# Staging ring for the early modulation-weight tiles in a two-layer diffusion trunk with PEER experts

A Trainium2 kernel in raw Bass, reviewed for correctness before it was run.

## The reference

~~~python
import math
import jax, jax.numpy as jnp
from jax import lax
import numpy as np
D_MODEL = 1024
BATCH = 1
SEQ = 128
DEPTH = 2
DEC_BATCH = 1
DEC_SEQ = 256
PAST_LEN = 128
GRID_W = 64
Q_BLOCK = 128
ROPE_BASE = 10000.0
NORM_EPS = 1e-6
DIFF_HEADS = 4
DIFF_QK_DIM = 32
DIFF_V_DIM = 2 * DIFF_QK_DIM
MLA_HEADS = 4
MLA_Q_RANK = 256
MLA_KV_RANK = 128
MLA_NOPE_DIM = 64
MLA_ROPE_DIM = 32
MLA_V_DIM = 64
GQA_HEADS = 8
GQA_KV_HEADS = 2
GQA_HEAD_DIM = 64
GQA_GROUP = GQA_HEADS // GQA_KV_HEADS
MIX_WIDTH = DIFF_HEADS * DIFF_V_DIM + MLA_HEADS * MLA_V_DIM + GQA_HEADS * GQA_HEAD_DIM
IN_SIZES = (DIFF_HEADS * 2 * DIFF_QK_DIM, DIFF_HEADS * 2 * DIFF_QK_DIM, DIFF_HEADS * DIFF_V_DIM,
            MLA_Q_RANK, MLA_KV_RANK, MLA_ROPE_DIM,
            GQA_HEADS * GQA_HEAD_DIM, GQA_KV_HEADS * GQA_HEAD_DIM, GQA_KV_HEADS * GQA_HEAD_DIM)
IN_WIDTH = (3 * DIFF_HEADS * 2 * DIFF_QK_DIM - DIFF_HEADS * 2 * DIFF_QK_DIM + DIFF_HEADS * DIFF_V_DIM
            + MLA_Q_RANK + MLA_KV_RANK + MLA_ROPE_DIM
            + GQA_HEADS * GQA_HEAD_DIM + 2 * GQA_KV_HEADS * GQA_HEAD_DIM)
PEER_HEADS = 8
PEER_N_KEYS = 128
PEER_N_EXPERTS = PEER_N_KEYS * PEER_N_KEYS
PEER_KEY_DIM = 256
PEER_TOPK = 16
PEER_BLOCK = 128
kernel_name = "hybrid_diffusion_peer_trunk_step"
def layer_norm(x, g=None, b=None):
    xf = x.astype(jnp.float32)
    mu = xf.mean(-1, keepdims=True)
    var = jnp.square(xf - mu).mean(-1, keepdims=True)
    y = (xf - mu) * lax.rsqrt(var + NORM_EPS)
    if g is not None:
        y = y * g.astype(jnp.float32) + b.astype(jnp.float32)
    return y.astype(x.dtype)
def rms_norm(x, g):
    xf = x.astype(jnp.float32)
    y = xf * lax.rsqrt(jnp.mean(xf * xf, -1, keepdims=True) + NORM_EPS) * g.astype(jnp.float32)
    return y.astype(x.dtype)
def axial_rope(rows, rot_dim):
    t = jnp.arange(rows * GRID_W)
    row = (t // GRID_W).astype(jnp.float32)
    col = (t % GRID_W).astype(jnp.float32)
    n_freq = rot_dim // 4
    inv = ROPE_BASE ** (-jnp.arange(n_freq, dtype=jnp.float32) / n_freq)
    ang = jnp.concatenate([row[:, None] * inv, col[:, None] * inv], axis=-1)
    return jnp.cos(ang), jnp.sin(ang)
def apply_rope(x, cs):
    cos, sin = cs
    half = x.shape[-1] // 2
    shape = (1, cos.shape[0]) + (1,) * (x.ndim - 3) + (half,)
    c = cos.reshape(shape)
    s = sin.reshape(shape)
    x1, x2 = x[..., :half], x[..., half:]
    return jnp.concatenate([x1 * c - x2 * s, x1 * s + x2 * c], axis=-1).astype(x.dtype)
def sweep_queries(fn, *qs):
    B, S = qs[0].shape[:2]
    nb = S // Q_BLOCK
    blocks = tuple(jnp.moveaxis(q.reshape((B, nb, Q_BLOCK) + q.shape[2:]), 1, 0) for q in qs)
    out = lax.map(lambda blk: fn(*blk), blocks)
    out = jnp.moveaxis(out, 0, 1)
    return out.reshape((B, S) + out.shape[3:])
def mixers(h, rope, ctx, lp, lambda_init):
    B, S, _ = h.shape
    proj = h @ lp['w_in']
    offs, acc = [], 0
    for sz in IN_SIZES[:-1]:
        acc += sz
        offs.append(acc)
    a_q, a_k, a_v, m_cq, m_ckv, m_kr, g_q, g_k, g_v = jnp.split(proj, offs, axis=-1)
    a_q = a_q.reshape(B, S, DIFF_HEADS, 2, DIFF_QK_DIM)
    a_k = a_k.reshape(B, S, DIFF_HEADS, 2, DIFF_QK_DIM)
    a_v = a_v.reshape(B, S, DIFF_HEADS, DIFF_V_DIM)
    q_mla = (rms_norm(m_cq, lp['mla_q_norm_g']) @ lp['mla_w_uq']).reshape(
        B, S, MLA_HEADS, MLA_NOPE_DIM + MLA_ROPE_DIM)
    q_nope, q_rope = q_mla[..., :MLA_NOPE_DIM], q_mla[..., MLA_NOPE_DIM:]
    m_ckv = rms_norm(m_ckv, lp['mla_kv_norm_g'])
    g_q = rms_norm(g_q.reshape(B, S, GQA_HEADS, GQA_HEAD_DIM), lp['gqa_q_norm_g'])
    g_k = rms_norm(g_k.reshape(B, S, GQA_KV_HEADS, GQA_HEAD_DIM), lp['gqa_k_norm_g'])
    g_v = g_v.reshape(B, S, GQA_KV_HEADS, GQA_HEAD_DIM)
    own_ctx = (a_k, a_v, m_ckv, m_kr, g_k, g_v)
    if ctx is None:
        keys = own_ctx
    else:
        rope_diff, rope_mla, rope_gqa = rope
        a_q = apply_rope(a_q, rope_diff)
        q_rope = apply_rope(q_rope, rope_mla)
        g_q = apply_rope(g_q, rope_gqa)
        own = (apply_rope(a_k, rope_diff), a_v, m_ckv, apply_rope(m_kr, rope_mla),
               apply_rope(g_k, rope_gqa), g_v)
        keys = tuple(jnp.concatenate([o, cc], axis=1) for o, cc in zip(own, ctx))
    k_a, v_a, ckv_all, kr_all, k_g, v_g = keys
    K = k_a.shape[1]
    dl = lp['diff_lambda'].astype(jnp.float32)
    lam = jnp.exp(jnp.sum(dl[0] * dl[1])) - jnp.exp(jnp.sum(dl[2] * dl[3])) + lambda_init
    scale_a = DIFF_QK_DIM ** -0.5
    def diff_block(qb):
        s = jnp.einsum('bqhcd,bkhcd->bhcqk', qb, k_a).astype(jnp.float32) * scale_a
        p = jax.nn.softmax(s, axis=-1)
        p = p[:, :, 0] - lam * p[:, :, 1]
        return jnp.einsum('bhqk,bkhe->bqhe', p.astype(v_a.dtype), v_a)
    out_a = sweep_queries(diff_block, a_q)
    out_a = (rms_norm(out_a, lp['diff_subln_g']) * (1.0 - lambda_init)).reshape(B, S, DIFF_HEADS * DIFF_V_DIM)
    kv = (ckv_all @ lp['mla_w_ukv']).reshape(B, K, MLA_HEADS, MLA_NOPE_DIM + MLA_V_DIM)
    k_nope, v_m = kv[..., :MLA_NOPE_DIM], kv[..., MLA_NOPE_DIM:]
    scale_b = (MLA_NOPE_DIM + MLA_ROPE_DIM) ** -0.5
    def mla_block(qn, qr):
        s = (jnp.einsum('bqhd,bkhd->bhqk', qn, k_nope)
             + jnp.einsum('bqhr,bkr->bhqk', qr, kr_all)).astype(jnp.float32) * scale_b
        p = jax.nn.softmax(s, axis=-1)
        return jnp.einsum('bhqk,bkhe->bqhe', p.astype(v_m.dtype), v_m)
    out_b = sweep_queries(mla_block, q_nope, q_rope).reshape(B, S, MLA_HEADS * MLA_V_DIM)
    scale_c = GQA_HEAD_DIM ** -0.5
    g_q = g_q.reshape(B, S, GQA_KV_HEADS, GQA_GROUP, GQA_HEAD_DIM)
    def gqa_block(qb):
        s = jnp.einsum('bqhgd,bkhd->bhgqk', qb, k_g).astype(jnp.float32) * scale_c
        p = jax.nn.softmax(s, axis=-1)
        return jnp.einsum('bhgqk,bkhd->bqhgd', p.astype(v_g.dtype), v_g)
    out_c = sweep_queries(gqa_block, g_q).reshape(B, S, GQA_HEADS * GQA_HEAD_DIM)
    mix = jnp.concatenate([out_a, out_b, out_c], axis=-1) @ lp['w_out']
    return mix, own_ctx
def peer_ffn(h, wq, keys, u_tab, v_tab):
    B, S, D = h.shape
    half = PEER_KEY_DIM // 2
    q = (h @ wq).reshape(B, S, PEER_HEADS, 2, half)
    s = jnp.einsum('bshcd,hckd->bshck', q, keys).astype(jnp.float32)
    s_top, i_top = lax.top_k(s, PEER_TOPK)
    cand = (s_top[..., 0, :, None] + s_top[..., 1, None, :]).reshape(B, S, PEER_HEADS, PEER_TOPK * PEER_TOPK)
    best_s, best_i = lax.top_k(cand, PEER_TOPK)
    e1 = jnp.take_along_axis(i_top[..., 0, :], best_i // PEER_TOPK, axis=-1)
    e2 = jnp.take_along_axis(i_top[..., 1, :], best_i % PEER_TOPK, axis=-1)
    experts = e1 * PEER_N_KEYS + e2
    gates = jax.nn.softmax(best_s, axis=-1).astype(h.dtype)
    nb = (B * S) // PEER_BLOCK
    xf = h.reshape(nb, PEER_BLOCK, D)
    ef = experts.reshape(nb, PEER_BLOCK, PEER_HEADS * PEER_TOPK)
    gf = gates.reshape(nb, PEER_BLOCK, PEER_HEADS * PEER_TOPK)
    def block(args):
        xb, eb, gb = args
        u = jnp.take(u_tab, eb, axis=0)
        act = jax.nn.gelu(jnp.einsum('td,tkd->tk', xb, u))
        return jnp.einsum('tk,tkd->td', gb * act, jnp.take(v_tab, eb, axis=0))
    return lax.map(block, (xf, ef, gf)).reshape(B, S, D)
def trunk_layer(x, cond, rope, ctx, lp, lambda_init, alpha):
    mod = jax.nn.silu(cond) @ lp['w_mod'] + lp['b_mod']
    sh1, sc1, g1, sh2, sc2, g2 = jnp.split(mod[:, None, :], 6, axis=-1)
    h = layer_norm(x) * (1.0 + sc1) + sh1
    mix, own_ctx = mixers(h, rope, ctx, lp, lambda_init)
    x = layer_norm(alpha * x + g1 * mix, lp['ln1_g'], lp['ln1_b'])
    h = layer_norm(x) * (1.0 + sc2) + sh2
    ff = peer_ffn(h, lp['peer_wq'], lp['peer_keys'], lp['peer_u'], lp['peer_v'])
    x = layer_norm(alpha * x + g2 * ff, lp['ln2_g'], lp['ln2_b'])
    return x, own_ctx
def setup_inputs(seed: int = 0) -> dict:
    key = jax.random.key(seed)
    ks = jax.random.split(key, 40)
    def nrm(k, shape, scale):
        return jax.random.normal(k, shape, jnp.float32) * scale
    out_scale = (8 * DEPTH) ** -0.25
    L, T, Bd = DEPTH, PAST_LEN, DEC_BATCH
    return {
        'x_prompt': nrm(ks[0], (BATCH, SEQ, D_MODEL), 1.0),
        'x_sample': nrm(ks[1], (DEC_BATCH, DEC_SEQ, D_MODEL), 1.0),
        'c': nrm(ks[2], (DEC_BATCH, D_MODEL), 1.0),
        'cache_diff_k': nrm(ks[3], (Bd, L, T, DIFF_HEADS, 2, DIFF_QK_DIM), 1.0),
        'cache_diff_v': nrm(ks[4], (Bd, L, T, DIFF_HEADS, DIFF_V_DIM), 1.0),
        'cache_mla_ckv': nrm(ks[5], (Bd, L, T, MLA_KV_RANK), 1.0),
        'cache_mla_krope': nrm(ks[6], (Bd, L, T, MLA_ROPE_DIM), 1.0),
        'cache_gqa_k': nrm(ks[7], (Bd, L, T, GQA_KV_HEADS, GQA_HEAD_DIM), 1.0),
        'cache_gqa_v': nrm(ks[8], (Bd, L, T, GQA_KV_HEADS, GQA_HEAD_DIM), 1.0),
        'c_ctx': nrm(ks[9], (D_MODEL,), 1.0),
        'w_mod': nrm(ks[10], (L, D_MODEL, 6 * D_MODEL), 0.5 * D_MODEL ** -0.5),
        'b_mod': nrm(ks[11], (L, 6 * D_MODEL), 0.02),
        'w_in': nrm(ks[12], (L, D_MODEL, IN_WIDTH), D_MODEL ** -0.5),
        'diff_lambda': nrm(ks[13], (L, 4, DIFF_QK_DIM), 0.1),
        'diff_subln_g': 1.0 + nrm(ks[14], (L, DIFF_V_DIM), 0.02),
        'mla_q_norm_g': 1.0 + nrm(ks[15], (L, MLA_Q_RANK), 0.02),
        'mla_kv_norm_g': 1.0 + nrm(ks[16], (L, MLA_KV_RANK), 0.02),
        'mla_w_uq': nrm(ks[17], (L, MLA_Q_RANK, MLA_HEADS * (MLA_NOPE_DIM + MLA_ROPE_DIM)), MLA_Q_RANK ** -0.5),
        'mla_w_ukv': nrm(ks[18], (L, MLA_KV_RANK, MLA_HEADS * (MLA_NOPE_DIM + MLA_V_DIM)), MLA_KV_RANK ** -0.5),
        'gqa_q_norm_g': 1.0 + nrm(ks[19], (L, GQA_HEAD_DIM), 0.02),
        'gqa_k_norm_g': 1.0 + nrm(ks[20], (L, GQA_HEAD_DIM), 0.02),
        'w_out': nrm(ks[21], (L, MIX_WIDTH, D_MODEL), MIX_WIDTH ** -0.5 * out_scale),
        'ln1_g': 1.0 + nrm(ks[22], (L, D_MODEL), 0.02),
        'ln1_b': nrm(ks[23], (L, D_MODEL), 0.02),
        'ln2_g': 1.0 + nrm(ks[24], (L, D_MODEL), 0.02),
        'ln2_b': nrm(ks[25], (L, D_MODEL), 0.02),
        'peer_wq': nrm(ks[26], (L, D_MODEL, PEER_HEADS * PEER_KEY_DIM), D_MODEL ** -0.5),
        'peer_keys': nrm(ks[27], (L, PEER_HEADS, 2, PEER_N_KEYS, PEER_KEY_DIM // 2), (PEER_KEY_DIM // 2) ** -0.5),
        'peer_u': nrm(ks[28], (L, PEER_N_EXPERTS, D_MODEL), D_MODEL ** -0.5),
        'peer_v': nrm(ks[29], (L, PEER_N_EXPERTS, D_MODEL), out_scale),
    }
def reference(x_prompt, x_sample, c, cache_diff_k, cache_diff_v, cache_mla_ckv, cache_mla_krope,
              cache_gqa_k, cache_gqa_v, c_ctx, w_mod, b_mod, w_in, diff_lambda, diff_subln_g,
              mla_q_norm_g, mla_kv_norm_g, mla_w_uq, mla_w_ukv, gqa_q_norm_g, gqa_k_norm_g, w_out,
              ln1_g, ln1_b, ln2_g, ln2_b, peer_wq, peer_keys, peer_u, peer_v):
    alpha = (2 * DEPTH) ** 0.25
    rows = x_sample.shape[1] // GRID_W
    rope = (axial_rope(rows, DIFF_QK_DIM), axial_rope(rows, MLA_ROPE_DIM), axial_rope(rows, GQA_HEAD_DIM))
    ctx_cond = c_ctx[None, :]
    yp, ys = x_prompt, x_sample
    new = [[], [], [], [], [], []]
    for l in range(DEPTH):
        lp = dict(w_mod=w_mod[l], b_mod=b_mod[l], w_in=w_in[l], diff_lambda=diff_lambda[l],
                  diff_subln_g=diff_subln_g[l], mla_q_norm_g=mla_q_norm_g[l], mla_kv_norm_g=mla_kv_norm_g[l],
                  mla_w_uq=mla_w_uq[l], mla_w_ukv=mla_w_ukv[l], gqa_q_norm_g=gqa_q_norm_g[l],
                  gqa_k_norm_g=gqa_k_norm_g[l], w_out=w_out[l], ln1_g=ln1_g[l], ln1_b=ln1_b[l],
                  ln2_g=ln2_g[l], ln2_b=ln2_b[l], peer_wq=peer_wq[l], peer_keys=peer_keys[l],
                  peer_u=peer_u[l], peer_v=peer_v[l])
        lambda_init = 0.8 - 0.6 * math.exp(-0.3 * l)
        yp, ctx_l = trunk_layer(yp, ctx_cond, None, None, lp, lambda_init, alpha)
        for lst, t in zip(new, ctx_l):
            lst.append(t)
        cached = (cache_diff_k[:, l], cache_diff_v[:, l], cache_mla_ckv[:, l], cache_mla_krope[:, l],
                  cache_gqa_k[:, l], cache_gqa_v[:, l])
        ys, _ = trunk_layer(ys, c, rope, cached, lp, lambda_init, alpha)
    new_diff_k = jnp.stack(new[0], axis=1)
    new_diff_v = jnp.stack(new[1], axis=1)
    new_mla_ckv = jnp.stack(new[2], axis=1)
    new_mla_krope = jnp.stack(new[3], axis=1)
    new_gqa_k = jnp.stack(new[4], axis=1)
    new_gqa_v = jnp.stack(new[5], axis=1)
    return (yp, ys, new_diff_k, new_diff_v, new_mla_ckv, new_mla_krope, new_gqa_k, new_gqa_v)
_drawn_inputs = setup_inputs
def setup_inputs(seed=0):
    import zlib
    import numpy as np
    out = dict(_drawn_inputs(seed))
    spreads = {}
    factors = {'cache_diff_k': 3.25,
     'cache_diff_v': 2.993,
     'cache_mla_ckv': 8.0,
     'cache_mla_krope': 8.0,
     'cache_gqa_k': 7.944,
     'cache_gqa_v': 6.623,
     'diff_lambda': 8.0,
     'diff_subln_g': 8.0,
     'mla_q_norm_g': 8.0,
     'mla_kv_norm_g': 2.738,
     'mla_w_uq': 4.944,
     'gqa_q_norm_g': 8.0,
     'gqa_k_norm_g': 8.459}
    for name, (base, spread) in spreads.items():
        noise = np.random.default_rng([zlib.crc32(name.encode()), seed]).standard_normal(out[name].shape)
        drawn = base * np.exp(spread * noise) if base else spread * noise
        out[name] = __import__('jax').numpy.asarray(drawn.astype(out[name].dtype))
    for name, factor in factors.items():
        out[name] = (out[name] * factor).astype(out[name].dtype)
    return out
~~~

## The kernel before

This version failed with a data race:

~~~text
RaceCondition: Single-core race (core 0)
WRITE(wide) without proper synchronization with prior op WRITE(wide) that updates mod_landed8 to 16, but this WRITE only waited on mod_landed8 >= 0. The prior op is SDMA packets on SWDGE queue 0 (qPoolDynamic) engines 0,1,2,3,4,5,6,7,8,9,10,11,12,13,14,15 (#8 on engine 0).
Prior Instruction I-330 :  PL DMACopy out=[dt.float32@wide_set+2048:[[4096, 128], [1, 2048]]] in=[dt.float32@in_w_mod_set+2097152:[[2048, 128], [1, 2048]]] queue=qPoolDynamic mode=Copy oob_is_err=True cce_op=AluOpType.bypass single_packet=False ant_dge_precooked=False  update:S[mod_landed8]+=16
Current Instruction I-14894 : DVE TensorScalarPtr wait:S[v_seq]>=33 out=[dt.float32@wide_set+1952:[[4096, 128], [1, 1024]]] in=[dt.float32@x_set+1024:[[3072, 128], [1, 1024]], dt.float32@small_set+28:[[64, 128], [1, 1]], dt.float32@small_set+30:[[64, 128], [1, 1]]] op0=AluOpType.subtract reverse0=False op1=AluOpType.mult reverse1=False apply_transpose=False is_tensor_scalar_addr=False is_scalar_tensor_tensor=False is_tensor_tensor_scan=False negate_second_output=False  update:S[v_seq]++1
~~~

Parts that the change does not touch are left out, as marked.

~~~python
import itertools
import math
from contextlib import ExitStack
import concourse.bass as bass
from concourse import mybir
F32 = mybir.dt.float32
I32 = mybir.dt.int32
U32 = mybir.dt.uint32
ALU = mybir.AluOpType
ACT = mybir.ActivationFunctionType
X = mybir.AxisListType.X
P = 128
D = 1024
KT = D // P
L = 2
PAST = 128
GRID_W = 64
EPS = 1e-6
ALPHA = (2 * L) ** 0.25
N_EXP = 128 * 128
TOPK = 16
R_HEADS = 8
SLOTS = R_HEADS * TOPK
AQ, AK, AV, CQ, CKV, KR, GQ, GK, GV, WIN = 0, 256, 512, 768, 1024, 1152, 1184, 1696, 1824, 1952
CA_K, CA_V, CA_CKV, CA_KR, CA_GK, CA_GV, CA_N = 0, 256, 512, 640, 672, 800, 928
G_Q, G_K, G_SUB, G_KV, G_CQ, G_N = 0, 64, 128, 192, 320, 576
WT = 2048 + 256
IN_T = 8
IN_C = WIN // IN_T
OUT_T = 4
WQ_T = 8
MOD_T = 4
UQ_N = 384
UKV_N = 512
MATS = 20
SCALE = [32 ** -0.5] * 8 + [96 ** -0.5] * 4 + [64 ** -0.5] * 8
RING = 17
WRING = 3
HALF = SLOTS // 2
PART = SLOTS // 4
TOKS = P // PART
STRIP = PART * PART // TOKS
GELU_C = (2 / math.pi) ** 0.5
BLOCKS = {"P": (0,), "S": (1, 2)}
KEYS = {"P": 1, "S": 3}
KV = 3840
AREA = KV + 4224
def lambda_init(l):
    return 0.8 - 0.6 * math.exp(-0.3 * l)
COST = {"mod": 2.8, "madd": 1.3, "cols": 1.5, "ln1": 5.5, "h_t": 2.5, "win": 6.8, "prep": (1.2, 7, 2.6, 3), "k_t": 2, "q_t": 4, "q_rope": 1.5,
        "qm_t": 1, "cache_t": 2, "kv_mla": 5, "heads": 2, "mix": 1, "wout": 3.6, "ln_x": (2.5, 5.2, 1.3, 1.3), "row": 0.5,
        "ln_h": 5.2, "route": 1.5, "topk": 4.7, "pick": (4.4, 6.5, 4.4, 6.5), "fin": (1.3, 6.5, 1.3, 1.3), "idx_t": 1}
def cost_of(x):
    c = COST[x[0]]
    c = c[x[4]] if type(c) is tuple else c
    return c / len(win_pieces(x[1], x[2])) if x[0] == "win" else c
PREP_PIECES = {"P": 2, "S": 4}
HEAD_TURNS = 3
SOON = 3
WIN_ORDER = (3, 4, 5, 6, 7, 0, 1, 2)
def ln1_steps(l, s, b):
    return [("ln1", l, s, b, 0), ("h_t", l, s, b, 0)]
def win_pieces(l, s):
    return range(2) if (l, s) == (1, "S") else (len(BLOCKS[s]),)
def win_steps(l, s):
    if (l, s) == (1, "S"):
        return soon_steps(l, s)
    out = []
    for n in WIN_ORDER:
        out += [("win", l, s, n, j) for j in win_pieces(l, s)]
        if n == 4:
            out += [("prep", l, s, b, 0) for b in BLOCKS[s]]
        if n == 7:
            out += [("prep", l, s, b, i) for b in BLOCKS[s] for i in range(1, max(PREP_PIECES[s] - 1, 2))]
    if s == "S":
        out += [("prep", l, s, b, 3) for b in BLOCKS[s]]
    return out
def soon_steps(l, s):
    def tiles(*places):
        return [("win", l, s, WIN_ORDER[i], j) for i in places for j in win_pieces(l, s)]
    def preps(*pieces):
        return [("prep", l, s, b, i) for i in pieces for b in BLOCKS[s]]
    out = [("win", l, s, WIN_ORDER[i], 1) for i in range(SOON)] + tiles(3)
    return out + preps(0) + tiles(4, 5) + preps(1) + tiles(6, 7) + preps(2, 3)
def key_steps(l, s):
    out = [("k_t", l, s, b, 0) for b in BLOCKS[s]]
    if s == "S":
        out += [("cache_t", l, s, 0, 0)]
    return out + [("kv_mla", l, s, 0, 0)]
def block_steps(l, s, b):
    out = [("q_t", l, s, b, 0), ("q_rope", l, s, b, 0), ("qm_t", l, s, b, 0)]
    out += [("heads", l, s, b, i) for i in range(MATS + HEAD_TURNS)]
    out += [("mix", l, s, b, 0), ("h_t", l, s, b, 1)]
    out += [("wout", l, s, b, n) for n in range(OUT_T)]
    out += [("ln_x", l, s, b, i) for i in range(4)] + [("ln_h", l, s, b, 0), ("h_t", l, s, b, 2)]
    for n in range(WQ_T + 1):
        out += [("route", l, s, b, n)]
        if n >= 2:
            out += [("topk", l, s, b, n - 2)]
        if n - 2 == R_HEADS // 2 - 1:
            out += [("pick", l, s, b, i) for i in (0, 1)]
        if n == WQ_T - 1:
            out += [("idx_t", l, s, b, 0)]
    return out + [("topk", l, s, b, R_HEADS - 1)] + [("pick", l, s, b, i) for i in (2, 3)] + [("idx_t", l, s, b, 1)]
def mod_steps(l, rows_=range(6)):
    return [("mod", l, "", row, c) for row in rows_ for c in range(MOD_T)]
def fill(steps, fillers, after):
    out, todo, due = [], list(fillers), 0
    for x in steps:
        out.append(x)
        due += after.get(x[0], 0)
        out += todo[:int(due)]
        todo, due = todo[int(due):], due % 1
    return out + todo
BEHIND = 4
LEAD = PART + 2 * BEHIND
BLEND = "u" * LEAD + ("vvvv" + "uuuu") * ((SLOTS - LEAD) // 4) + "v" * (SLOTS - (SLOTS - LEAD))
H_BACK = 96
PACE = {"u": 0.5, "v": 1.0}
def weave(l, b, side, beside=()):
    side = with_rows(side) + [("row", l, "", b, gate_row(l, b))]
    out = []
    cost, done = sum(cost_of(x) for x in side if x not in beside), 0
    count = {"u": 0, "v": 0}
    acts_due = []
    ahead = [0.0] + list(itertools.accumulate(PACE[kind] for kind in BLEND[4:]))
    def gathers_to(n):
        while sum(count.values()) < n:
            at = sum(count.values())
            kind = BLEND[at]
            k = count[kind]
            run = len(BLEND[at:n]) - len(BLEND[at:n].lstrip(kind))
            if kind == "v":
                run = -(-run // 4) * 4
            run = min(run, k // PART * PART + PART - k)
            if kind == "u" and acts_due:
                run = min(run, acts_due[0] - k)
            out.append((kind, l, "", b, (k, run)))
            count[kind] += run
            if acts_due and (count["u"] == acts_due[0] or kind == "v" and count["u"] == SLOTS):
                out.append(("act", l, "", b, acts_due.pop() // PART - 1))
            if kind == "u" and count[kind] % PART == 0:
                out.append(("gelu", l, "", b, count[kind] // PART - 1))
                acts_due.append(count[kind] + BEHIND)
    gathers_to(4)
    for x in side:
        out.append(x)
        done += 0 if x in beside else cost_of(x)
        gathers_to(4 + sum(w <= ahead[-1] * done / cost + 1e-6 for w in ahead[1:]))
    gathers_to(2 * SLOTS)
    return out
def fins(l, b):
    return [("fin", l, "", b, i) for i in range(4)]
def early_mod(x):
    return x[0] == "mod" and (x[1] == 0 or x[3] < 4)
def plan():
    p, s1, s2 = ln1_steps(0, "P", 0), ln1_steps(0, "S", 1), ln1_steps(0, "S", 2)
    win = win_steps(0, "P")
    first = mod_steps(0, (1, 0))
    steps = [("cond", 0, "", 0, 0)] + first[:2] + p[:1] + first[2:] + [("madd", 0, "", 0, 0), ("cols", 0, "", 0, 0)] + p[1:]
    steps += win[:1] + s1[:1] + win[1:2] + s2[:1] + win[2:]
    prompt = key_steps(0, "P") + block_steps(0, "P", 0)
    mix, norm = prompt.index(("mix", 0, "P", 0, 0)), prompt.index(("ln_h", 0, "P", 0, 0))
    cut = prompt.index(("pick", 0, "P", 0, 1)) + 1
    project = prompt.index(("wout", 0, "P", 0, OUT_T - 1)) + 1
    rest = mod_steps(0, (5,)) + mod_steps(1, range(4))
    steps += fill(prompt[:mix], mod_steps(0, (2,)) + [("madd", 0, "", 0, 1)] + mod_steps(0, (3, 4)) + rest[:2],
                  {"k_t": 1, "kv_mla": 1, "q_t": 1, "qm_t": 2, "heads": 0.45})
    steps += prompt[mix:project] + [("madd", 0, "", 0, 2), ("cols", 0, "", 0, 1)]
    steps += with_rows(fill(prompt[project:norm], s1[1:] + s2[1:] + rest[2:4], {"ln_x": 1.5}))
    steps += fill(prompt[norm:cut], rest[4:] + [("madd", 0, "", 0, 3), ("cols", 1, "", 0, 0)], {"route": 1, "topk": 0.5, "pick": 4})
    sample = win_steps(0, "S")
    project = [x for x in sample if x[0] == "win"]
    search = fill(prompt[cut:], project, {"topk": 1, "pick": 2})
    steps += weave(0, 0, search + [x for x in sample if x[0] != "win"] + key_steps(0, "S") + block_steps(0, "S", 1), project)
    steps += weave(0, 1, fins(0, 0) + block_steps(0, "S", 2) + mod_steps(1, (4, 5)) + [("cols", 1, "", 0, 1)])
    steps += weave(0, 2, fins(0, 1) + ln1_steps(1, "P", 0) + win_steps(1, "P") + ln1_steps(1, "S", 1) + key_steps(1, "P") + block_steps(1, "P", 0))
    soon = [("win", 1, "S", n, 0) for n in WIN_ORDER[:SOON]]
    steps += weave(1, 0, fins(0, 2)[:1] + soon + fins(0, 2)[1:] + ln1_steps(1, "S", 2) + win_steps(1, "S") + key_steps(1, "S")
                   + block_steps(1, "S", 1), soon)
    steps += weave(1, 1, fins(1, 0) + block_steps(1, "S", 2))
    steps += weave(1, 2, fins(1, 1)) + with_rows(fins(1, 2))
    return with_h(steps)
def with_h(steps):
    for i in range(3 * L):
        l, b = divmod(i, 3)
        at = next(j for j, x in enumerate(steps) if x[0] == "h_t" and x[1] == l and x[3:] == (b, 2))
        if i > 0:
            was = divmod(i - 1, 3)
            at = max(at, next(j for j, x in enumerate(steps) if x[0] == "v" and (x[1], x[3]) == was and x[4][0] >= H_BACK))
        assert at < steps.index(("u", l, "", b, (0, 4)))
        steps = steps[:at + 1] + [("h_b", l, "", b, 0)] + steps[at + 1:]
    return steps
def gate_row(l, b):
    return 16 * l + 10 + int(b > 0)
def rows_wanted(x):
    kind, l, s, b, e = x
    st = {"P": 0, "S": 1}.get(s, int(b > 0))
    return tuple(16 * l + (2 * r + st if r < 6 else 6 + r) for r in
                 {("ln_x", 0): (2,), ("ln_x", 2): (6,), ("ln_x", 3): (7,), ("fin", 2): (8,), ("fin", 3): (9,)}.get((kind, e), ()))
def with_rows(steps):
    return [y for x in steps for y in [("row", x[1], "", 0, j) for j in rows_wanted(x)] + [x]]
STEPS = plan()
MODS = [x for x in STEPS if x[0] == "mod"]
for at, step in enumerate(STEPS):
    assert step[0] != "row" or all(STEPS.index(y) < at for y in MODS if y[1] == step[4] // 16 and y[3] == step[4] % 16 // 2)
EARLY = sum(early_mod(x) for x in MODS)
SUMS = sum(x[0] == "madd" for x in STEPS)
MOD_RING = RING // 2
assert all(early_mod(x) for x in MODS[:EARLY])
def route_banks(e, mm):
    return (mm + 1, mm) if e == 1 else (mm, mm + (e < WQ_T))
def banks_used(x):
    kind, l, s, i, e = x
    if early_mod(x):
        return 0, 0
    if kind == "heads":
        return int(e < MATS), int(2 <= e < MATS + 2)
    if kind == "route":
        return (e < WQ_T) + (e > 0), 0
    return {"idx_t": (0, 1), "act": (0, 1), "cond": (0, 1), "mod": (1, 0), "cols": (1, 0), "row": (2, 0), "h_t": (0, 2), "k_t": (0, 2), "q_t": (1, 2), "qm_t": (0, 1),
            "cache_t": (0, 2), "kv_mla": (4 + KEYS.get(s, 0), 0), "win": (1, 0), "wout": (1, 0)}.get(kind, (0, 0))
def walk():
    mm = t = slot = 0
    for x in STEPS:
        yield x, mm, t, slot
        a, b = banks_used(x)
        mm, t = mm + a, t + b
        if x[0] in "uv":
            slot += x[4][1]
GATHERS = [(x[0], (3 * x[1] + x[3]) * SLOTS + x[4][0] + i) for x in STEPS if x[0] in "uv" for i in range(x[4][1])]
def column(i):
    return i // PART * PART + i % 4 * (PART // 4) + i % PART // 4
def spare_slot(what, first):
    kind, l, i = what
    if l > 0 or first > STEPS.index(("topk", 0, "P", 0, R_HEADS - 1)):
        return None
    if kind == "win" and i in WIN_ORDER[3:5]:
        return WRING + WIN_ORDER.index(i) - 3
    if kind == "wq" and i in (3, 7):
        return WRING + 2
    return None
def load_plan():
    at = list(enumerate(STEPS))
    steps_at = {x: i for i, x in at}
    tiles = []
    for i, (kind, l, s, b, e) in at:
        if kind == "mod" and not early_mod((kind, l, s, b, e)):
            tiles.append([("mod", l, MOD_T * b + e), i, i])
        if kind == "win" and e == win_pieces(l, s)[0]:
            tiles.append([("win", l, b), i, steps_at[kind, l, s, b, win_pieces(l, s)[-1]]])
        if kind == "kv_mla":
            tiles.append([("ukv", l, 0), i, i])
        if kind == "q_t":
            tiles.append([("uq", l, 0), i, i])
        if kind == "wout":
            tiles.append([("wout", l, e), i, i])
        if kind == "route" and e < WQ_T:
            tiles.append([("wq", l, e), i, i + 1])
        if kind == "route" and e > 0:
            next(y for y in reversed(tiles) if y[0] == ("wq", l, e - 1))[2] = i
    out = []
    ring, turns, used = 0, {}, {}
    for n, tile in enumerate(tiles):
        what, first, last = tile
        slot = spare_slot(what, first)
        if slot is None:
            slot, ring = ring % WRING, ring + 1
        turns[slot] = turns.get(slot, 0) + 1
        issue = 0
        if slot in used:
            issue = used[slot] + 1
        elif slot == WRING + 2:
            issue = STEPS.index(("wout", 0, "P", 0, 0)) + 1
        used[slot] = last
        tile += [slot, turns[slot], issue - 1]
        assert issue <= first, (what, issue, first)
        out.append((issue, first, "tile", n, what))
    for l in range(L):
        ends = [i for i, x in at if x[0] == "heads" and x[1] == l - 1 and x[3] == 2]
        out.append((max(ends) + 2 if ends else 0, max(ends) + 3 if ends else len(STEPS), "cache", l, ("cache", l)))
    return sorted(out, key=lambda x: (x[0], x[1])), tiles
def trunk_program(nc, t_in, t_out):
    with ExitStack() as ctx:
        def sb(name, shape, dt=F32):
            return ctx.enter_context(nc.sbuf_tensor(name, shape, dt))
        def ps(name, shape):
            return ctx.enter_context(nc.psum_tensor(name, shape, F32))
        def sem(name):
            return ctx.enter_context(nc.semaphore(name))
        expert = sb("expert", [P, RING, D])
        wt = sb("wt", [P, WRING, WT])
        x = sb("x", [P, 3, D])
        hT = sb("hT", [P, KT, 3 * P])
        wide = sb("wide", [P, 4096])
        tok = sb("tok", [P, D])
        tmp = sb("tmp", [P, 1280])
        area = sb("area", [P, AREA])
        cache = sb("cache", [P, CA_N])
        ident = sb("ident", [P, P])
        iota = sb("iota", [P, TOPK])
        rope = sb("rope", [P, 2, 192])
        gain = sb("gain", [P, L, G_N])
        neglam = sb("neglam", [P, L])
        small = sb("small", [P, 64])
        newton = sb("newton", [P, 24])
        neg_max = sb("neg_max", [P, MATS])
        row_sum = sb("row_sum", [P, MATS])
        csp = sb("csp", [P, KT, 62])
        mods = sb("mods", [P, D])
        mod_t = sb("mod_t", [P, L, 2, KT, 4])
        sel = sb("sel", [P, 32])
        plus = sb("plus", [P, 8])
        i16 = sb("i16", [P, 16, TOPK], U32)
        bi = sb("bi", [P, R_HEADS, TOPK], U32)
        bit = sb("bit", [P, SLOTS], U32)
        eidx = sb("eidx", [P, 2, SLOTS], I32)
        gate = sb("gate", [P, 2, SLOTS])
        eidx_t = sb("eidx_t", [P, 2, P], I32)
        dots = sb("dots", [P, SLOTS])
        acts = sb("acts", [P, 2, TOKS, PART])
        gelu = sb("gelu", [P, 2, PART])
        strip = sb("strip", [P, 2, 4, STRIP])
        acc = ps("acc", [P, D])
        mm2 = ps("mmb", [P, D])
        mmb = [mm2[:, 512 * i:512 * (i + 1)] for i in range(2)]
        hb = ps("hb", [P, D])
        trb = ps("trb", [P, 512])
        ob = ps("ob", [P, 512])
        def cut(t, at, shape):
            n = int(math.prod(shape))
            v = t[:, at:at + n]
            if len(shape) == 2:
                v = v.rearrange("p (a b) -> p a b", b=shape[1])
            if len(shape) == 3:
                v = v.rearrange("p (a b c) -> p a b c", b=shape[1], c=shape[2])
            return v
        def proj(b):
            j = max(b - 1, 0)
            return wide[:, j * WIN:(j + 1) * WIN]
        def part(l, b):
            return (3 * l + b) % 2
        def views(first, last, *shapes):
            out, at = [], first
            for shape in shapes:
                out.append(cut(area, at, shape))
                at += int(math.prod(shape))
            assert at <= last, (at, last)
            return out
        kdT, kgT, kmT, ckvT, vm = views(0, KV, (2, 384), (384,), (4, 384), (384,), (3, 256))
        qdT, qgT, qmT, qm, cqT, E, ET, od = views(KV, AREA, (2, P), (4, P), (4, P), (UQ_N,), (2, P), (2, 384), (2, 384),
                                                  (512,))
        qT, rs, rep, cand, cand2, eq, v16, i16f, best, bf, e1 = views(
            KV, AREA, (2, 2, P), (2, 2, P), (2, P), (16, 16), (256,), (4, TOPK, 16), (16, TOPK), (R_HEADS, 2, TOPK),
            (R_HEADS, TOPK), (SLOTS,), (SLOTS,))
        e1_each = cut(area, KV + 3712, (TOKS * SLOTS,))
        e2 = cand2[:, 0:SLOTS]
        dlam = cut(area, 0, (L, P))
        cond_rows = area[0:2 * KT, L * P:L * P + P]
        cond_e = area[0:2 * KT, L * P + P:L * P + 2 * P]
        t1, t2 = tmp[:, 0:640], tmp[:, 640:1280]
        tile_slots = [wt[:, i, :] for i in range(WRING)] + [area[:, KV + i * WIN:KV + (i + 1) * WIN] for i in range(2)]
        tile_slots += [area[:, 0:WT]]
        first_norm = {1: wide[:, WIN:WIN + D], 2: wide[:, WIN + D:WIN + 2 * D]}
        def mod_place(k):
            if k <= MOD_RING:
                return k, 1
            return (k - 1 - MOD_RING) % MOD_RING, (k - 1 - MOD_RING) // MOD_RING + 2
        def mod_slot(k):
            i = mod_place(k)[0]
            if i == MOD_RING:
                return wide[:, 2048:4096]
            return expert[:, 2 * i:2 * i + 2, :].rearrange("p a d -> p (a d)")
        const_in = sem("const_in")
        cache_in = sem("cache_in")
        w_in_slot = [sem(f"w_in_slot{i}") for i in range(WRING + 3)]
        cond_in = sem("cond_in")
        mods_zero = sem("mods_zero")
        mods_in = sem("mods_in")
        mod_full = sem("mod_full")
        mod_added = sem("mod_added")
        mod_landed = [sem(f"mod_landed{i}") for i in range(MOD_RING + 1)]
        first_ready = sem("first_ready")
        mods_summed = sem("mods_summed")
        xp_in = sem("xp_in")
        x_in = sem("x_in")
        mm_full = sem("mm_full")
        mm_free = sem("mm_free")
        t_full = sem("t_full")
        t_free = sem("t_free")
        sc_full = sem("sc_full")
        nmax_ready = sem("nmax_ready")
        o_full = sem("o_full")
        o_free = sem("o_free")
        lam_dots = sem("lam_dots")
        lam_exp = sem("lam_exp")
        cond_exp = sem("cond_exp")
        cond_silu = sem("cond_silu")
        tok_ready = sem("tok_ready")
        prep_done = sem("prep_done")
        roped = sem("roped")
        kv_stored = sem("kv_stored")
        gate_diff = sem("gate_diff")
        gate_exp = sem("gate_exp")
        topk_done = sem("topk_done")
        idx_ready = sem("idx_ready")
        landed = [sem(f"landed{i}") for i in range(RING)]
        h_placed = sem("h_placed")
        dot_ready = sem("dot_ready")
# ... lines 410 to 469 left out
        def _(pool):
            table = t_in["experts"].rearrange("e (h d) -> (e h) d", h=2)
            pool.memset(mods[:], 0.0).then_inc(mods_zero, 1)
            for k, (_, l, _, row, c) in enumerate(MODS[:EARLY]):
                if k == MOD_RING + 1:
                    pool.wait_ge(mm_free, mm_after[tile_uses[WRING + 1][2]])
                if k > MOD_RING:
                    was = next(i for i in range(k - 1, -1, -1) if mod_place(i)[0] == mod_place(k)[0])
                    pool.wait_ge(mod_full, was + 1)
                pool.dma_start(mod_slot(k), t_in["w_mod"][l, MOD_T * row + c]).then_inc(mod_landed[mod_place(k)[0]], 16)
                if k == 1:
                    pool.memset(csp[:], 0.0).then_inc(mods_zero, 1)
                if k == MOD_RING:
                    pool.memset(strip[:], 0.0).then_inc(strip_zero, 1)
            pool.wait_ge(mod_full, EARLY)
            halves = 0
            at_idx = {}
            for (kind, l, s, b, e), mm, t, slot in walk():
# ... lines 488 to 492 left out
                for k in range(k0, k0 + n):
# ... lines 494 to 497 left out
                    if kind == "v" and k % HALF == 0:
                        pool.wait_ge(t_free, at_idx[l, b, k // HALF] + 1)
                    if g >= RING:
                        was, i = GATHERS[g - RING]
                        pool.wait_ge(dot_ready if was == "u" else slot_done, i + 1)
                    if kind == "u":
                        at = eidx[:, part(l, b), k:k + 1]
                    else:
                        at = eidx_t[:, part(l, b), column(k):column(k) + 1]
                    pool.indirect_dma_start(expert[:, g % RING, :], None, table, bass.IndirectOffsetOnAxis(at, 0)
                                            ).then_inc(landed[g % RING], 16)
        @block.tensor
        def _(pe):
# ... lines 511 to 528 left out
            for (kind, l, s, b, e), mm, t, slot in walk():
                B = BLOCKS.get(s, ())
                NB, KB = len(B), KEYS.get(s, 0)
                K = KB * P
# ... lines 533 to 766 left out
                if kind == "v":
                    k0, cnt = e
                    for k in range(k0, k0 + cnt, 4):
# ... lines 770 to 778 left out
                        for half, i in itertools.product(range(2), range(4)):
                            cs = slice(half * 512, half * 512 + 512)
                            if half == 0:
                                pe.wait_ge(landed[(g + i) % RING], 16 * ((g + i) // RING + 1))
                            m = pe.matmul(acc[32 * i:32 * i + 32, cs], strip[:, q % 2, i, at:at + 32],
                                          expert[:, (g + i) % RING, cs], start=k < 4, stop=False,
                                          skip_group_check=True)
                            if half == 1:
                                m.then_inc(slot_done, 1)
        @block.scalar
        def _(act):
# ... lines 790 to 809 left out
            for (kind, l, s, b, e), mm, t, slot in walk():
                B = BLOCKS.get(s, ())
                NB, KB = len(B), KEYS.get(s, 0)
                K = KB * P
# ... lines 814 to 969 left out
        def _(v):
# ... lines 971 to 1073 left out
            for (kind, l, s, b, e), mm, t, slot in walk():
                B = BLOCKS.get(s, ())
                NB, KB = len(B), KEYS.get(s, 0)
                K = KB * P
# ... lines 1078 to 1266 left out
                if kind == "u":
# ... lines 1268 to 1270 left out
                    for k in range(k0, k0 + cnt):
                        g = slot + k - k0
                        r = g % RING
                        v.wait_ge(landed[r], 16 * (g // RING + 1))
                        v.tensor_tensor_reduce(expert[:, r, :], expert[:, r, :], hb[:], 1.0, 0.0,
                                               ALU.mult, ALU.add, dots[:, k:k + 1]).then_inc(dot_ready, 1)
# ... lines 1277 to 1313 left out
N_CONST = 4
_OUTS = (("y_prompt", (P, D)), ("y_sample", (2 * P, D)), ("diff_k", (L, P, 256)), ("diff_v", (L, P, 256)),
# ... lines 1316 to 1333 left out
def kernel(x_prompt, x_sample, c, cache_diff_k, cache_diff_v, cache_mla_ckv, cache_mla_krope,
# ... lines 1335 to 1340 left out
    A = np.asarray
# ... lines 1342 to 1348 left out
    arrays = {
        "ident": np.eye(P, dtype=np.float32),
        "iota": np.tile(np.arange(TOPK, dtype=np.float32), (P, 1)),
# ... lines 1352 to 1371 left out
    t_in = {k: nc.dram_tensor(f"in_{k}", v.shape, F32, kind="ExternalInput").ap() for k, v in arrays.items()}
    t_out = {k: nc.dram_tensor(f"out_{k}", shape, F32, kind="ExternalOutput").ap() for k, shape in _OUTS}
# ... lines 1374 to 1381 left out
~~~

## The change

The first modulation weight tiles are streamed through pairs of expert slots before any expert gather needs them, plus one extra tile parked in the upper half of `wide`. The change fixes the ring at seven expert pairs instead of deriving it from `RING`. The eight tiles loaded without waiting are then exactly the eight that the first normalised blocks need (rows 1 and 0, four tiles each). The tile in `wide` is meant to be used up before the sample blocks' first norms are written there.

~~~diff
--- before.py
+++ after.py
@@ -205,9 +205,9 @@
 for at, step in enumerate(STEPS):
     assert step[0] != "row" or all(STEPS.index(y) < at for y in MODS if y[1] == step[4] // 16 and y[3] == step[4] % 16 // 2)
 EARLY = sum(early_mod(x) for x in MODS)
 SUMS = sum(x[0] == "madd" for x in STEPS)
-MOD_RING = RING // 2
+MOD_RING = 7
 assert all(early_mod(x) for x in MODS[:EARLY])
 def route_banks(e, mm):
     return (mm + 1, mm) if e == 1 else (mm, mm + (e < WQ_T))
 def banks_used(x):
~~~

## The check

The check is the build for the chip, then a run in the instruction-level simulator with its race detector on. The run must end, and the outputs must be finite and agree with the reference within bounds. The ways it can end:

A. it passes
B. a data race: two accesses to the same memory (SBUF, PSUM or DRAM) that nothing orders, a PSUM bank conflict among them
C. a semaphore race: a wait that different increments can meet, or an increment or clear that is not ordered with a wait and can change what the wait sees
D. deadlock or hang: instructions wait on each other for ever, whether the build finds the cycle, the simulator stops, or the run times out
E. NaN or inf turns up in an output or on the way
F. wrong values: finite, but they differ from the reference by more than the check allows
G. a read of memory that was never written or still holds another tile's data, or an access out of bounds
H. the build refuses the kernel: no space, an operand or instruction that the hardware rules do not allow, or a check of the builder such as low-precision accumulation
I. the chip stops the program with an error

## The review, before the run

**What failed before.** With `RING = 17`, `MOD_RING` was 8, so tile k=8 landed in `wide[:, 2048:4096]`. `MODS` begins with `mod_steps(0, (1, 0))`, which is k=0..7. Tile 8 is row 2, column 0, and its step is filled into `prompt[:mix]`, after `ln1` of sample blocks 1 and 2. Those norms go to `first_norm`, that is `wide` 1952..2976 and 2976..4000. The vector engine therefore wrote over a tile that had not been used, which is the reported race.

**The `wide` slot now.** `mod_place(7)` is (7, 1), and `mod_slot` sends i == `MOD_RING` to `wide`. Tile 7 is row 0, c=3, the last of `first`.
- The plan runs `first[2:] + [("madd", 0, "", 0, 0), ("cols", 0, "", 0, 0)]`, then `p[1:]`, `win[:1]`, and only then `s1[:1]`.
- The chain is: DMA increments `mod_landed[7]` to 16, TensorE waits and multiplies, `mod_full` reaches 8, the first `madd` uses the sum, and the `ln1` of block 1 follows.
- This orders both the DMA write and the TensorE read before the vector write, provided `madd` runs on VectorE behind `mod_full`. Its body is hidden. An add of PSUM into `mods` fits VectorE, since GpSimd has no PSUM access.
- Prompt projections use `wide` 0..1951 and do not touch the slot.

**Ring arithmetic.** k=0..6 take pairs 0..6, which are expert slots 0..13. k=8 maps to place 0, turn 2. k=14 maps to place 6, turn 2. k=15 maps to place 0, turn 3. The turns give waits of 16, 32, 48 on one semaphore per slot, so no two tiles in flight share one. The DMA page of the Trainium skill asks for exactly this, because only the full count means all data landed.

**Reuse of a pair.** For k=8, `was` is 0 and Pool waits `mod_full >= 1`. For k=15, `was` is 8 and the wait is 9. `mod_full` rises once per tile in `MODS` order, so each wait means TensorE has finished with the old tile.

**Deadlock.** `if k == MOD_RING + 1` now holds back k=8 until `mm_free` shows that the fifth projection tile is done. That tile needs only modulation tiles 0..7, all issued earlier without a wait. Tile 8 is first wanted after all of `win_steps(0, "P")`. There is no cycle. The `strip` memset moves to k=7, still ahead of that wait.

**Hand-over to the gathers.** `pool.wait_ge(mod_full, EARLY)` with EARLY = 24 + 16 = 40 precedes every gather, so slots 0..13 are free by then. Slots 14..16 are now first written by a gather.

**Gather ring of 17.** This was already there, but the old run stopped before reaching it. `GATHERS[g - RING]` gives the previous user and waits on `dot_ready` or `slot_done`. Both counts run in block order with one increment per slot. VectorE and TensorE use `g % RING` and `16 * (g // RING + 1)`. Groups of four may wrap, because each matmul takes its own modulus. Nothing needs an even ring or a multiple of four.

**Space, shapes, numerics.** The buffers are unchanged and one semaphore fewer is allocated. The earlier build reached simulation, so space and operand rules are closed. `STEPS`, PSUM banks and values do not depend on `MOD_RING`.

**Least trust.** The hidden `madd`/`cols` waits deserve the least trust, since they must carry tile 7's completion to VectorE before `first_norm` is written. After them come the late stages, which the previous run never reached.

Chances: A 0.83, B 0.07, C 0.02, D 0.03, E 0.01, F 0.02, G 0.01, H 0.01, I 0.00.

Forecast: A

## The result

The version passed the check. It also gave the right result on a Trainium2 chip.

## Why

The earlier failure fixes the cause. The read offset 2097152 in the race message is 8 × 262144, and one tile is 128 × 2048 = 262144 values, so the transfer was tile index 8 of layer 0: row 2, c = 0. With `MOD_RING = RING // 2` = 8, `mod_place(8)` gave place 8, which is `wide[:, 2048:4096]`. The vector write at `wide` offset 1952, 1024 wide, reads `x_set+1024`, so it is the first norm of block 1. It overlaps that tile in columns 2048 to 2975 of `wide` and carries no wait on `mod_landed8`.

The plan shows why no wait stood between them. `MODS` opens with `first = mod_steps(0, (1, 0))`, which is k = 0 to 7. Row 2 of layer 0 enters only through the `fill` over `prompt[:mix]`, after `s1[:1]` and `s2[:1]`. The tile was still due to be read when the norm reached its place. A wait on landing alone would not have saved it, because the norm would then overwrite a tile that TensorE had yet to use.

**The tile in `wide` now.** With `MOD_RING = 7`, place 7 belongs to k = 7: row 0, c = 3, the last of `first`. The plan puts `("madd", 0, "", 0, 0), ("cols", 0, "", 0, 0)` next, and `s1[:1]` only after them, one projection step later. The sum follows tile 7, so in plan order the norm comes after both the landing and the matmul that reads the tile. Later tiles use `(k - 1 - MOD_RING) % MOD_RING`, which never gives 7, so no modulation tile is loaded into `wide` again.

**Reuse of the pairs.** k = 8 takes place 0, turn 2, after `pool.wait_ge(mod_full, was + 1)` with `was` = 0. k = 15 takes place 0, turn 3, behind k = 8. The last early tile, k = 39, takes place 3, turn 6. Each place has its own semaphore. The Trainium skill's DMA page asks for one semaphore per in-flight slot, since two transfers sharing one can satisfy a wait too early.

**The Pool gate.** The line `if k == MOD_RING + 1` moves from k = 9 to k = 8. In code order the projection tiles follow all eight tiles of `first`, and those are issued before the gate. Pool at k = 8 therefore waits for work that needs nothing behind the gate.

**Gathers.** `pool.wait_ge(mod_full, EARLY)`, with `EARLY` = 40, stands before the gather loop. Expert slots 0 to 13 are therefore free, slots 14 and 15 are no longer staged, and slot 16 was not staged before either.

Two slips sit on either side. The value 8 raced, as shown. The value 6 (not run) would place the gate at k = 7. Tile 7's matmul stands before the projections in TensorE's order, so TensorE would wait for tile 7 to land. Pool would hold that load until a later projection finished, and neither could go on. This reading takes `mm_after` and `tile_uses` to mean what their names say.

The evidence does not settle how `madd` and the first norm wait, nor which wait carries tile 7's completion to VectorE. Those bodies are left out. The clean pass shows that an ordering exists, not which line makes it.

## On a chip

A pass by itself is not a result on a chip; the Trainium skill's DMA page says that only the full semaphore count means all data has landed. Here the chip also gave the right result, which agrees with an order made by semaphores, though one result does not cover every timing.

## The review in hindsight

The forecast was right. The step that decided it was placing tile 8 and tile 7 in the plan: "Tile 7 is row 0, c=3, the last of `first`", followed by the order of `madd`, `cols`, `win[:1]` and `s1[:1]`. That showed the tile in `wide` now dies before the norm, where the old one was still to be read.

The deadlock paragraph mattered as much. It noticed that `if k == MOD_RING + 1` moves with the constant and checked that the projection the gate waits for "needs only modulation tiles 0..7, all issued earlier without a wait". It stopped short of saying that this leaves no slack: a ring one smaller would, on the same reading, put a needed tile behind the gate (not run).

The review also said openly that the `madd` and `cols` waits were out of sight and ranked them as least trusted, and the pass agrees with its assumption. No real flaw stands in the argument.

## What to carry to other kernels

When a staging place is borrowed from a buffer with another use, list which tile lands there and find its last read in the plan; it must come before the buffer's next writer, and a wait must carry that order from the reading engine to the writing one. A wait on landing is not enough if the tile is still to be read. When one constant sets both a ring's length and the position of a gate, count both again: check that everything the gate waits for needs only loads issued before it.
